# A change to a kernel

A Trainium2 kernel in raw Bass. Each change is traced through the code before it is run; then its result is given, and at the end why.

## The inputs

From the reference program:

~~~python
D_MODEL = 2048
BATCH = 1
SEQ = 256
DEPTH = 1
D_MIX = D_MODEL
D_POOL = D_MIX // 4
D_HYENA = 3 * D_MIX // 8
D_GMLP = D_MIX - D_POOL - D_HYENA
POOL_WINDOWS = (2, 4, 8, 16)
N_POOL_GROUPS = len(POOL_WINDOWS)
POOL_GROUP_DIM = D_POOL // N_POOL_GROUPS
HYENA_GROUP_DIM = 128
N_HYENA_GROUPS = D_HYENA // HYENA_GROUP_DIM
FILTER_BANDS = 16
FILTER_EMB = 1 + 2 * FILTER_BANDS
FILTER_HIDDEN = 64
DECAY_TARGET = 1e-2
FAST_DECAY_PCT = 0.3
SLOW_DECAY_PCT = 1.5
CHUNK = 128
GMLP_HEAD_DIM = 128
N_GMLP_HEADS = D_GMLP // GMLP_HEAD_DIM
D_IN_PROJ = D_POOL + 3 * D_HYENA + 2 * D_GMLP
D_FF = 5632
CONV_WIDTH = 3
RMS_EPS = 1e-6
LN_EPS = 1e-5
N_MIXERS = 4
Q_BLOCK = 128
EPS = 1e-6
FOX_HEADS = 16
FOX_HEAD_DIM = D_MODEL // FOX_HEADS
LRU_WIDTH = 2688
LRU_BLOCKS = 16
LRU_BLOCK_DIM = LRU_WIDTH // LRU_BLOCKS
CONV_WIDTH_2 = 4
LRU_C = 8.0
SB_HEADS = 16
SB_HEAD_DIM = D_MODEL // SB_HEADS
MLSTM_HEADS = 4
MLSTM_QK_DIM = D_MODEL // 2 // MLSTM_HEADS
MLSTM_CHUNK = 64
def setup_inputs(seed=0):
    out = dict(first_inputs(seed))
    for name, value in second_inputs(seed + 1).items():
        if name != "x":
            out[name + "_2"] = value
    return out
def setup_inputs(seed=0):
    import zlib
    import numpy as np
    out = dict(_drawn_inputs(seed))
    spreads = {}
    factors = {'pool_b': 2.668,
     'hy_short_b': 5.814,
     'hy_filt_freq1': 8.0,
     'hy_filt_freq2': 8.0,
     'gm_ln_b': 6.35,
     'ffn_conv_b': 3.434}
    for name, (base, spread) in spreads.items():
        noise = np.random.default_rng([zlib.crc32(name.encode()), seed]).standard_normal(out[name].shape)
        drawn = base * np.exp(spread * noise) if base else spread * noise
        out[name] = __import__('jax').numpy.asarray(drawn.astype(out[name].dtype))
    for name, factor in factors.items():
        out[name] = (out[name] * factor).astype(out[name].dtype)
    return out
~~~

## The kernel

This version passes the check below. Parts that the changes do not touch are left out, as marked.

~~~python
import math
from contextlib import ExitStack
import numpy as np
import concourse.bass as bass
from concourse import mybir
F = mybir.dt.float32
R = mybir.dt.float32r
ALU = mybir.AluOpType
ACT = mybir.ActivationFunctionType
AX = mybir.AxisListType
P = 128
T = 256
D = 2048
KD = D // P
FF = 5632
FF2 = 8192
HY = 768
NH = 16
UN = 8 * 258
RAW = 4
RING = 3
RMS_EPS = 1e-6
LN_EPS = 1e-5
NEG = -1e30
MAGIC = 12582912.0
TWO_PI = (6.28125, 0.0019350051879882812, 3.0199160296e-07)
VW = (D + NH) // 8
COLS = {}
# ... lines 29 to 33 left out
NCOL = _at
IN_GROUPS = []
# ... lines 36 to 41 left out
OUT_ORDER = list(range(4, 10)) + list(range(4)) + list(range(10, KD))
UP_GROUPS = [(kind, j, 256 * j + (FF if kind == "val" else 0)) for j in range(FF // 256) for kind in ("gate", "val")]
_qk = [(kind, j, 256 * j + (D if kind == "k" else 0)) for j in range(8) for kind in ("q", "k")]
_v = [("v", j, 2 * D + VW * j) for j in range(8)]
FOX_GROUPS = _qk[:2] + [_v[7]] + _v[0:4] + _qk[2:] + _v[4:7]
W1_GROUPS = [("w1", j, 256 * j) for j in range(FF2 // 256)]
U_IN = 0
U_OUT = U_IN + 2 * len(IN_GROUPS)
U_UP = U_OUT + KD
U_DOWN = U_UP + 2 * len(UP_GROUPS)
U_FOX = U_DOWN + FF // P
U_FO = U_FOX + 2 * len(FOX_GROUPS)
U_W1 = U_FO + KD
U_W2 = U_W1 + 2 * len(W1_GROUPS)
NU = U_W2 + FF2 // P
def unit_of(g, half):
    return 2 * half + g if g < 2 else 2 * g + half
def group_done(u0, g):
    return u0 + unit_of(g, 1) + 1
SIDE = {
# ... lines 62 to 79 left out
LAST_MIX = (4, 5)
LAST_VALUES = range(9, NH)
CONV = {key: n for n, key in enumerate(
    [(kind, j) for kind, j, _ in IN_GROUPS if kind in ("x1", "v", "x0")] + [(kind, j) for kind, j, _ in UP_GROUPS])}
FOX_PAIR = {}
for _kind, _j, _ in FOX_GROUPS:
    FOX_PAIR[_kind, _j] = (4, 5) if (_kind, _j) == ("v", 7) else (0, 1) if (len(FOX_PAIR) - (len(FOX_PAIR) > 2)) % 2 == 0 else (2, 3)
V_ORDER = {7: 0, 0: 1, 1: 2, 2: 3, 3: 4, 4: 5, 5: 6, 6: 7}
POOLED = (0, 5, 11, 18, 26)
VALUES_V = (*[10] * 8, 12, 12, 14, 14, 16, 16, 16, 14)
ROWS = ((U_OUT, KD, (3, 1, 2, 0)), (U_DOWN, FF // P, (1, 0, 2, 3)), (U_FO, KD, (3, 0, 1, 2)), (U_W2, FF2 // P, (1, 0, 2, 3)))
ROW0 = (0, 16, 60, 76)
BANKS = ((4, 5), (6, 7), (0, 1), (2, 3))
QS = [(j, h) for j in range(4) for h in range(2)]
QS_LAST = [(j, h) for h in range(2) for j in range(4)]
def row_slot(stage, k):
    return (k - ROWS[stage][1]) % 16
def two_block_program(nc, A, out, cum):
    with ExitStack() as ctx:
        def sb(name, shape, dt=F):
            return ctx.enter_context(nc.sbuf_tensor(name, shape, dt))
        def sem(name):
            return ctx.enter_context(nc.semaphore(name))
# ... lines 103 to 106 left out
        hhi, hlo = hh[:, :, 0:T], hh[:, :, T:2 * T]
        X = sb("X", [P, KD, T])
        M = sb("M", [P, 18560])
        cols = sb("cols", [P, NCOL])
        ident = sb("ident", [P, P])
        st = sb("st", [P, 80])
        onesr = sb("ones", [P, P], R)
        ones = onesr[:, :].bitcast(F)
        rb = sb("rb", [P, T])
        edge = sb("edge", [P, 64])
        bank = [ctx.enter_context(nc.psum_tensor(f"bank{i}", [P, 512], F)) for i in range(8)]
        def view(a, n, *shape):
            v = M[:, a:a + n]
            if len(shape) == 2:
                v = v.rearrange("p (a b) -> p a b", a=shape[0])
            return v
        def col(name, i, p=P):
            return cols[0:p, COLS[name] + i:COLS[name] + i + 1]
        def piece(q):
            return X[:, 2 * q:2 * q + 2, :].rearrange("p c t -> p (c t)")
        actT = view(0, 4096, 16, T)
        CS = view(4096, 1024)
        Cf, Sf = CS[:, 0:T], CS[:, T:2 * T]
        Cb, Sb = (CS[:, a:a + T].rearrange("p (m t) -> p m t", m=2) for a in (512, 768))
        FT = view(2560, 512)
# ... lines 132 to 150 left out
        Xt = Xf.rearrange("p (h f) -> p h f", h=2)
        V = Xf[:, 0:1536].rearrange("p (h c) -> p h c", h=2)
# ... lines 153 to 166 left out
        PT = view(12032, 3840, 10, 384)
# ... lines 168 to 185 left out
        SS = [st[:, a:a + n] for a, n in ((0, 2), (2, 2), (4, 2), (48, 8), (6, 2), (56, 8))]
        SS0 = (0, 2, 4, 6, 14, 16)
        DROP = [(view(0, D), view(D, D)), (view(4096, D), view(6144, D)), (view(4096, D), view(6144, D)),
# ... lines 189 to 202 left out
        s_hx, s_lx, s_sqx = (sem(n) for n in ("s_hx", "s_lx", "s_sqx"))
        s_var, s_root, s_rcp = (sem(n) for n in ("s_var", "s_root", "s_rcp"))
        s_ss, s_red, s_rr, s_dg, s_bc, s_rb = (sem(n) for n in ("s_ss", "s_red", "s_rr", "s_dg", "s_bc", "s_rb"))
        s_gainf, s_gain1, s_gain3, s_xt, s_xg, s_yg = (sem(n) for n in ("s_gainf", "s_gain1", "s_gain3", "s_xt", "s_xg", "s_yg"))
# ... lines 207 to 213 left out
        s_ahi, s_alo, s_row, s_xsum = (sem(n) for n in ("s_ahi", "s_alo", "s_row", "s_xsum"))
# ... lines 215 to 217 left out
        s_xres, s_m2, s_part, s_ty, s_tx, s_fd = (sem(n) for n in ("s_xres", "s_m2", "s_part", "s_ty", "s_tx", "s_fd"))
# ... lines 219 to 227 left out
                c = groups[g][2]
                units.append((w[1024 * half:1024 * half + 1024, c:c + n].rearrange("(k p) c -> p k c", p=P), 8, n))
        assert len(units) == NU
        def row_done(stage, q):
            return (s_row, 7 * stage + q + 1) if q < 7 or stage == 3 else (s_unit, ROWS[stage][0] + ROWS[stage][1])
        def row_input(stage, c):
            if stage == 0:
                return (s_pd, c + 1) if c < 4 else (s_idftd, 3 * (c - 4) + 3) if c < 10 else (s_mixd, c - 9)
            return ((s_fact, c + 1), (s_pvt, c + 1), (s_m2, c + 1))[stage - 1]
        def hycols(blk):
            return [col("hyw", w * 18 + blk) for w in range(3)], col("hyb", blk)
        def ffcols(blk):
            return [col("ffw", w * 88 + blk) for w in range(3)], col("ffb", blk)
        def conv_tiles(kind, j, n):
            if kind == "x1":
                return (*hycols(6 + 2 * j + n), cx[:, n, :], actT[:, n, :])
            if kind == "v":
                return (*hycols(12 + 2 * j + n), cx[:, 2 + n, :], actT[:, 2 + n, :])
            if kind == "x0":
                return (*hycols(2 * j + n), actT[:, 4 + 2 * j + n, :], actT[:, 2 * (j % 2) + n, :])
            if kind == "gate":
                return (*ffcols(2 * j + n), fg[:, 2 * (j % 2) + n, :], fs[n])
            return (*ffcols(44 + 2 * j + n), fv[:, n, :], fs[2 + n])
        def sync(e):
            def load(i):
                src, k, n = units[i]
                dst = raw[i % RAW][:, 0:k * n]
                if k > 1:
                    dst = dst.rearrange("p (k c) -> p k c", k=k)
                if i >= RAW:
                    e.wait_ge(s_lo, i - RAW + 1)
                e.dma_start(dst, src).then_inc(s_raw[i % RAW], 16)
            src = units[0][0]
            for m in range(4):
                e.dma_start(raw[0][:, 512 * m:512 * m + 512].rearrange("p (k c) -> p k c", k=2), src[:, 2 * m:2 * m + 2, :]).then_inc(
                    s_w0[m] if m < 3 else s_raw[0], 16)
            load(1)
# ... lines 265 to 272 left out
            for q, (j, h) in enumerate(QS_LAST[:7]):
                e.wait_ge(s_fd, q + 1)
                e.dma_start(out[:, h, 512 * j:512 * j + 512], Xt[:, h, 512 * j:512 * j + 512]).then_inc(s_outd, 16)
            e.wait_ge(s_outd, 7 * 16)
            e.wait_ge(s_outp, 16)
        def gpsimd(e):
            e.memset(ones, 1.0).then_inc(s_ones, 1)
            e.wait_ge(s_raw[1], 16)
            e.dma_start(ident[:, :], A["ident"]).then_inc(s_id, 16)
            for dst, src in ((fe[0:33, :], A["feat"]), (f1, A["filt"])):
                e.dma_start(dst, src).then_inc(s_feat, 16)
            e.wait_ge(s_unit, 3)
            for dst, src in ((w3, A["w3"]), (CS, A["cs"])):
                e.dma_start(dst, src).then_inc(s_const, 16)
            e.dma_start(decay, A["decay"][:, :, 0:384]).then_inc(s_decay, 16)
            e.wait_ge(s_lx, 16)
            e.wait_ge(s_sqx, 2)
            e.dma_start(FT, A["ft"]).then_inc(s_ft, 16)
            e.dma_start(skips, A["skip_row"]).then_inc(s_ft, 16)
            e.wait_ge(s_unit, 7)
            for dst, src in ((lng, A["gm_ln_g"].partition_broadcast(P)), (lnb, A["gm_ln_b"].partition_broadcast(P)), (wsT, A["gm_w_sT"])):
                e.dma_start(dst, src).then_inc(s_ln, 16)
            e.wait_ge(s_f3d, 9)
            e.dma_start(decay, A["decay"][:, :, 384:768]).then_inc(s_decay, 16)
# ... lines 297 to 311 left out
            e.wait_ge(s_napp, 4)
            e.dma_start(Xt, A["xt"]).then_inc(s_again, 16)
            e.wait_ge(s_unit, U_UP)
            e.dma_start(gfr, A["gf_row"].partition_broadcast(P)).then_inc(s_gainf, 16)
            e.wait_ge(s_xg, 2)
            e.wait_ge(s_unit, U_FOX + 4)
            for dst, src in ((tri, A["tri"]), (msk, A["mask"]), (fb2t, A["fox_b2"])):
                e.dma_start(dst, src).then_inc(s_fox, 16)
            e.wait_ge(s_cumd, 1)
            e.dma_start(cum[:, :], cT).then_inc(s_cdram, 16)
# ... lines 322 to 338 left out
        def scalar(e):
            done = [0]
            def split(upto):
                while done[0] <= min(upto, NU - 1):
                    i = done[0]
                    n = units[i][1] * units[i][2]
                    e.wait_ge(s_raw[i % RAW], 16 * (i // RAW + 1))
                    if i >= RING:
                        e.wait_ge(s_unit, i - RING + 1)
                    e.activation(whi[i % RING][:, 0:n], raw[i % RAW][:, 0:n], ACT.Copy).then_inc(s_hi, 1)
                    done[0] += 1
            def sqrt_table():
                e.activation(st[:, 40:41], ones[:, 0:1], ACT.Sqrt)
            def high(q, gname):
                for c in (2 * q, 2 * q + 1):
                    e.activation(hhi[:, c, :], X[:, c, :], ACT.Copy, scale=col(gname, c)).then_inc(s_hx, 1)
            def square_sum(stage, q, src, at):
                if SS0[stage] + q > 1:
                    e.wait_ge(s_ss, SS0[stage] + q - 1)
                e.activation(DROP[stage][q % 2], src, ACT.Square, accum_out=SS[stage][:, at:at + 1]).then_inc(s_ss, 1)
            def turned(stage, j, gname):
                for i in range(4):
                    c = 4 * j + i
                    if i % 2 == 0:
                        e.wait_ge(s_xt, 8 * stage + 2 * j + i // 2 + 1)
                    e.activation(hhi[:, c, :], bank[4 + 2 * (j % 2) + i // 2][:, i % 2 * T:i % 2 * T + T], ACT.Copy,
                                 scale=col(gname, c)).then_inc(s_hx, 1)
            def root(n, dst):
                e.wait_ge(s_var, n)
                e.activation(dst, dst, ACT.Sqrt).then_inc(s_root, 1)
            def input_high(stage, k):
                u0, n, _ = ROWS[stage]
                if k >= n:
                    return
                c = OUT_ORDER[k] if stage == 0 else k
                e.wait_ge(*row_input(stage, c))
                e.wait_ge(s_unit, u0 - 1 if k < 3 else u0 if k < 16 else u0 + k - 15)
                src = (actT, fact, actT, mact)[stage]
                e.activation(hhi[:, row_slot(stage, k), :], src[:, c, :], ACT.Copy).then_inc(s_ahi, 1)
            def small_terms(b, dst):
                return e.activation(dst, bank[b][:, T:2 * T], ACT.Copy)
            def middle_tap(kind, j, pair, done):
                cg = CONV[kind, j]
                e.wait_ge(s_unit, done)
                if cg >= 2:
                    e.wait_ge(s_cv2, 4 * cg - 4)
                for n in range(2):
                    small_terms(pair + n, conv_tiles(kind, j, n)[3]).then_inc(s_cvs, 1)
                if cg == 0:
                    split(4)
                    sine(0)
                for n in range(2):
# ... lines 391 to 396 left out
                    elif kind == "val" and j:
                        e.wait_ge(s_fact, 2 * j)
                    e.activation(dst, src, ACT.Identity, bias=bias, scale=ws[1]).then_inc(s_cv1, 1)
            def sine(n):
                e.wait_ge(s_fa, n + 1)
                p = 64 + 64 * n
                e.activation((fe if n else fh)[0:p, :], fa[0:p, :], ACT.Sin).then_inc(s_sin, 1)
            def values(h):
                b = 4 + h % 2 if h < 8 else 4 + h % 4
                e.wait_ge(s_pv, h + 1)
                e.activation(actT[:, h, :], bank[b][:, 0:T], ACT.Copy).then_inc(s_pvt, 1)
            def side(i):
                for what, n in SIDE.get(i, ()):
# ... lines 410 to 420 left out
                    elif what == "filter4":
                        for jj, dst in enumerate((kA, kB)):
                            e.wait_ge(s_f4, 4 * n + jj + 1)
                            e.activation(dst[:, 1, n * 384:n * 384 + 384], bank[4 + jj][:, 0:384], ACT.Copy).then_inc(s_f4e, 1)
                    elif what == "idft":
                        e.wait_ge(s_idft, n + 1)
# ... lines 427 to 482 left out
            def group(i, ahead=True):
                split(i + 2)
                side(i)
                split(i + 3)
                side(i + 1)
                if ahead:
                    split(i + 4)
            def rows(stage):
                u0, n, _ = ROWS[stage]
                for k in range(n - 1):
                    split(u0 + k + 2)
                    input_high(stage, k + 3)
            def joined(stage, gname):
                last = ROWS[stage][0] + ROWS[stage][1] - 1
                split(last + 2)
                sqrt_table()
                turned(stage, 0, gname)
                turned(stage, 1, gname)
                split(last + 3)
                turned(stage, 2, gname)
                turned(stage, 3, gname)
                e.wait_ge(s_xsum, 8 * stage + 8)
                for h in range(2):
                    square_sum(stage, h, Xt[:, h, :], h)
# ... lines 507 to 594 left out
            for g in range(len(W1_GROUPS)):
                i, b = U_W1 + 2 * g, 2 * (g % 3)
                group(i, ahead=g != len(W1_GROUPS) - 1)
                e.wait_ge(s_unit, group_done(U_W1, g))
                for n in range(2):
                    small_terms(b + n, mact[:, 2 * g + n, :]).then_inc(s_ms, 1)
            rows(3)
            sqrt_table()
            for q, (j, h) in enumerate(QS_LAST):
                e.wait_ge(*row_done(3, q))
                square_sum(5, q, bank[BANKS[j][h]][:, :], q)
                if j == 3:
                    e.wait_ge(s_ss, SS0[5] + q + 1)
                    e.wait_ge(s_part, 2 * h + 2)
                    e.activation(r_t[:, h:h + 1], SS[5][:, q:q + 1], ACT.Sqrt, bias=part[:, h:h + 1], scale=1.0 / D).then_inc(s_root, 1)
            x = Xt[:, 1, 1536:D]
            e.wait_ge(s_ty, 1)
            e.activation(x, bank[BANKS[0][0]][:, :], ACT.Copy).then_inc(s_tx, 1)
            e.wait_ge(s_tx, 1)
            e.dma_start(out[:, 1, 1536:D], x).then_inc(s_outp, 16)
        def vector(e):
            done = [0]
            def split(upto):
                while done[0] <= min(upto, NU - 1):
                    i = done[0]
                    n = units[i][1] * units[i][2]
                    e.wait_ge(s_hi, i + 1)
                    e.tensor_tensor(wlo[i % RING][:, 0:n], raw[i % RAW][:, 0:n], whi[i % RING][:, 0:n].bitcast(F), ALU.subtract).then_inc(s_lo, 1)
                    done[0] += 1
            lows = [0]
            def low(q, gname):
                for c in (2 * q, 2 * q + 1):
                    lows[0] += 1
                    e.wait_ge(s_hx, lows[0])
                    e.scalar_tensor_tensor(hlo[:, c, :], X[:, c, :], col(gname, c), hhi[:, c, :].bitcast(F), ALU.mult, ALU.subtract).then_inc(s_lx, 1)
            def turned(j, gname):
                for i in range(4):
                    c = 4 * j + i
                    lows[0] += 1
                    e.wait_ge(s_hx, lows[0] + 1 - i % 2)
                    e.scalar_tensor_tensor(hlo[:, c, :], bank[4 + 2 * (j % 2) + i // 2][:, i % 2 * T:i % 2 * T + T], col(gname, c),
                                           hhi[:, c, :].bitcast(F), ALU.mult, ALU.subtract).then_inc(s_lx, 1)
            reds = [0]
            def reduced(stage, dst):
                reds[0] += 1
                e.wait_ge(s_ss, SS0[stage] + 8)
                e.tensor_reduce(dst, SS[stage].rearrange("p (h j) -> p h j", h=2), AX.X, ALU.add).then_inc(s_red, 1)
                e.wait_ge(s_red, reds[0])
            dgs = [0]
            def diagonal(r):
                for h in range(2):
                    e.tensor_scalar(dg[:, h, :], ident[:, :], r[:, h:h + 1], None, ALU.mult).then_inc(s_dg, 1)
            def spread_out(n):
                e.wait_ge(s_bc, n)
                e.tensor_copy(rb[:, :], bank[7][:, 0:T]).then_inc(s_rb, 1)
                e.wait_ge(s_rb, n)
            def root(n, sums, scale, eps, dst):
                e.tensor_scalar(dst, sums, scale, eps, ALU.mult, ALU.add).then_inc(s_var, 1)
                e.wait_ge(s_root, n)
                e.reciprocal(dst, dst).then_inc(s_rcp, 1)
            inputs = [0]
            def input_low(stage, k):
                u0, n, _ = ROWS[stage]
                if k >= n:
                    return
                c = OUT_ORDER[k] if stage == 0 else k
                inputs[0] += 1
                src = (actT, fact, actT, mact)[stage]
                e.wait_ge(s_ahi, inputs[0])
                e.tensor_tensor(hlo[:, row_slot(stage, k), :], src[:, c, :], hhi[:, row_slot(stage, k), :].bitcast(F), ALU.subtract).then_inc(s_alo, 1)
            def conv(kind, j, pair, done):
                cg = CONV[kind, j]
                tiles = [conv_tiles(kind, j, n) for n in range(2)]
# ... lines 668 to 670 left out
                for n in range(2):
                    e.wait_ge(s_cvs, 2 * cg + n + 1)
                    e.tensor_tensor(tiles[n][3], bank[pair + n][:, 0:T], tiles[n][3], ALU.add).then_inc(s_cv0, 1)
                if cg == 0:
                    split(4)
# ... lines 676 to 679 left out
                for n, (ws, bias, dst, src) in enumerate(tiles):
                    e.wait_ge(s_cv1, 2 * cg + n + 1)
                    e.scalar_tensor_tensor(dst[:, 1:T], src[:, 0:T - 1], ws[0], dst[:, 1:T], ALU.mult, ALU.add).then_inc(s_cv2, 1)
                for n, (ws, bias, dst, src) in enumerate(tiles):
                    e.wait_ge(s_cv2, 4 * cg + n + 1)
                    e.scalar_tensor_tensor(dst[:, 0:T - 1], src[:, 1:T], ws[2], dst[:, 0:T - 1], ALU.mult, ALU.add).then_inc(s_cv2, 1)
            def sine(layer):
                at, p = 6 * layer, 64 + 64 * layer
                a, k = fa[0:p, :], fn[0:p, :]
                e.wait_ge(s_fmm, layer + 1)
                e.tensor_scalar(a, bank[4 + layer][0:p, 0:T], col("filt", 2 * layer, p), col("filt", 2 * layer + 1, p), ALU.add, ALU.mult).then_inc(s_sine, 1)
                e.wait_ge(s_sine, at + 1)
                e.tensor_scalar(k, a, 1.0 / (2 * math.pi), MAGIC, ALU.mult, ALU.add).then_inc(s_sine, 1)
                e.wait_ge(s_sine, at + 2)
                e.tensor_scalar(k, k, -MAGIC, None, ALU.add).then_inc(s_sine, 1)
                for n, c in enumerate(TWO_PI):
                    e.wait_ge(s_sine, at + 3 + n)
# ... lines 697 to 715 left out
            def filter4(n):
                s = slice(n * 384, n * 384 + 384)
                for jj, k in enumerate((kA, kB)):
                    odd = bank[6 + jj][:, 0:384]
                    e.wait_ge(s_f4, 4 * n + 2 + jj + 1)
                    e.wait_ge(s_f4e, 2 * n + jj + 1)
                    e.tensor_tensor(k[:, 0, s], odd, k[:, 1, s], ALU.add).then_inc(s_f4s, 1)
                    e.wait_ge(s_f4s, 4 * n + 2 * jj + 1)
                    if jj:
                        e.tensor_tensor(k[:, 1, s], odd, k[:, 1, s], ALU.subtract).then_inc(s_f4s, 1)
                    else:
                        e.tensor_tensor(k[:, 1, s], k[:, 1, s], odd, ALU.subtract).then_inc(s_f4s, 1)
            def dft(i):
                m, n = i // 2, i % 2
                bA, bB, s = 4 + 2 * n, 5 + 2 * n, slice(n * 384, n * 384 + 384)
                e.wait_ge(s_dft, i + 1)
                if m:
                    e.wait_ge(s_pq, 2 * (i - 2) + 2)
                e.tensor_tensor(Pq[:, m, s], bank[bA][:, 0:384], kA[:, m, s], ALU.mult).then_inc(s_dftd, 1)
                e.tensor_tensor(tmp[:, 2 * n, :], bank[bB][:, 0:384], kB[:, m, s], ALU.mult).then_inc(s_dftd, 1)
                e.tensor_tensor(Qq[:, m, s], bank[bA][:, 0:384], kB[:, m, s], ALU.mult).then_inc(s_dftd, 1)
                e.tensor_tensor(tmp[:, 2 * n + 1, :], bank[bB][:, 0:384], kA[:, m, s], ALU.mult).then_inc(s_dftd, 1)
            def idft(j):
                even, odd = bank[4 + j % 4][:, 0:P], z[:, j, P:T]
                e.wait_ge(s_odd, j + 1)
                e.tensor_tensor(z[:, j, P - 1::-1], even, odd, ALU.subtract).then_inc(s_idftd, 1)
                e.wait_ge(s_idftd, 3 * j + 1)
                e.tensor_tensor(odd, even, odd, ALU.add).then_inc(s_idftd, 1)
                e.wait_ge(s_idftd, 3 * j + 2)
                e.wait_ge(s_cv2, 4 * CONV["x0", j // 2] + 4)
                e.tensor_tensor(actT[:, 4 + j, :], actT[:, 4 + j, :], z[:, j, :], ALU.mult).then_inc(s_idftd, 1)
            def mix(j):
                e.wait_ge(s_mix, j + 1)
                e.wait_ge(s_bs, 16)
                if j >= 2:
                    e.wait_ge(s_mixd, j - 1)
                e.tensor_tensor(mb[:, j % 2, :].rearrange("p (n q) -> p n q", n=2), bank[4 + j % 4][:, 0:T].rearrange("p (n q) -> p n q", n=2),
                                bsb[:, j * P:j * P + P].unsqueeze(1).to_broadcast([P, 2, P]), ALU.add).then_inc(s_mixb, 1)
                e.wait_ge(s_mixb, j + 1)
                e.wait_ge(s_gelu, j + 1)
                e.tensor_tensor(actT[:, 10 + j, :], mb[:, j % 2, :], actT[:, 10 + j, :], ALU.mult).then_inc(s_mixd, 1)
            def pool_out(n):
                e.wait_ge(s_unit, U_IN + 2 * (12 + n // 2) + 2)
                for m in (0, 1):
                    a0 = pp[:, 3 * m, 16:16 + T]
                    e.wait_ge(s_pgs, n + m + 1)
                    e.tensor_tensor(a0, bank[n + m][:, 0:T], a0, ALU.add).then_inc(s_pe, 1)
# ... lines 763 to 822 left out
            def sums():
                e.wait_ge(s_cum, 2)
                e.tensor_scalar(cT, bank[5][0:16, 0:T], -1.0, None, ALU.mult).then_inc(s_cumd, 1)
                e.wait_ge(s_cum, 6)
                e.tensor_copy(ctok.rearrange("p (h c) -> p h c", h=2),
                              bank[4][:, 0:64].rearrange("p (h c) -> p h c", h=2)[:, :, 0:NH]).then_inc(s_cumd, 1)
# ... lines 829 to 844 left out
            def divide(h):
                s = Sx[:, h % 4, :]
                sm = st[:, 26 + 2 * (h % 2):28 + 2 * (h % 2)]
                e.wait_ge(s_ex, 2 * h + 2)
                e.reciprocal(sm, sm).then_inc(s_dv, 1)
                e.wait_ge(s_dv, 3 * h + 1)
                e.tensor_scalar(s[:, 0:P], s[:, 0:P], sm[:, 0:1], None, ALU.mult).then_inc(s_dv, 1)
                e.tensor_scalar(s[:, P:384], s[:, P:384], sm[:, 1:2], None, ALU.mult).then_inc(s_dv, 1)
# ... lines 853 to 933 left out
            def group(i, ahead=True):
                split(i + 2)
                side(i)
                split(i + 3)
                side(i + 1)
                if ahead:
                    split(i + 4)
            def rows(stage):
                u0, n, _ = ROWS[stage]
                for k in range(n - 1):
                    split(u0 + k + 2)
                    input_low(stage, k + 3)
            def joined(stage, gname):
                def added(q):
                    j, h = QS[q]
                    x = Xt[:, h, 512 * j:512 * j + 512]
                    e.wait_ge(*row_done(stage, q))
                    e.tensor_tensor(x, bank[BANKS[j][h]][:, :], x, ALU.add).then_inc(s_xsum, 1)
# ... lines 952 to 1019 left out
            def out_of_psum(kind, j, done):
                e.wait_ge(s_unit, done)
                at = 4 * j + (2 if kind == "k" else 0)
                tiles = [qk[:, 4 * (j % 2) + n + (2 if kind == "k" else 0), :] for n in range(2)]
                for n, b in enumerate(FOX_PAIR[kind, j]):
                    e.wait_ge(s_qks, at + n + 1)
                    e.tensor_tensor(tiles[n], bank[b][:, 0:T], tiles[n], ALU.add).then_inc(s_qk0, 1)
                for n in range(2):
                    e.wait_ge(s_qk0, at + n + 1)
                    e.scalar_tensor_tensor(tiles[n], tiles[n], P ** -0.5 if kind == "q" else 1.0, rb[:, :], ALU.mult, ALU.mult).then_inc(s_qk, 1)
# ... lines 1030 to 1041 left out
            def gained(stage, q, y, g):
                j, h = (QS if stage == 3 else QS_LAST)[q]
                e.wait_ge(s_ss, SS0[stage] + q + 1)
                e.tensor_tensor(y[:, h, 512 * j:512 * j + 512], bank[BANKS[j][h]][:, :], g[:, 512 * j:512 * j + 512], ALU.mult).then_inc(s_yg, 1)
            def behind_attention(q):
                j, h = QS[q]
                x = Xt[:, h, 512 * j:512 * j + 512]
                e.wait_ge(s_yg, q + 1)
                e.scalar_tensor_tensor(x, ytok[:, h, 512 * j:512 * j + 512], r_y[:, h:h + 1], x, ALU.mult, ALU.add).then_inc(s_xres, 1)
# ... lines 1051 to 1085 left out
            def three_chunks(h):
                p = part[:, h:h + 1]
                e.wait_ge(s_ss, SS0[5] + 4 * h + 3)
                e.tensor_reduce(p, SS[5][:, 4 * h:4 * h + 3], AX.X, ALU.add).then_inc(s_part, 1)
                e.wait_ge(s_part, 2 * h + 1)
                e.scalar_tensor_tensor(p, p, 1.0 / D, v_2[:, h:h + 1], ALU.mult, ALU.add).then_inc(s_part, 1)
            def last_root(h):
                e.wait_ge(s_root, 8 + h)
                e.reciprocal(r_t[:, h:h + 1], r_t[:, h:h + 1]).then_inc(s_rcp, 1)
                e.wait_ge(s_rcp, 8 + h)
            def result(q):
                j, h = QS_LAST[q]
                x = Xt[:, h, 512 * j:512 * j + 512]
                e.wait_ge(s_yg, 8 + q + 1)
                e.scalar_tensor_tensor(x, ytail[:, h, 512 * j:512 * j + 512], r_t[:, h:h + 1], x, ALU.mult, ALU.add).then_inc(s_fd, 1)
# ... lines 1101 to 1111 left out
            result(3)
            gained(5, 7, ytail, g3r)
            last_root(1)
            e.tensor_scalar(dg[:, 0, :], ident[:, :], r_t[:, 1:2], None, ALU.mult).then_inc(s_dg, 1)
            for q in range(4, 7):
                result(q)
        def tensor(e):
            def turn(stage, j):
                e.wait_ge(*((s_xsum, 8 * stage + 2 * j + 2) if stage < 2 else (s_xres, 2 * j + 2)))
                if j >= 2:
                    e.wait_ge(s_lx, 16 * (stage + 1) + 4 * (j - 1))
                for i in range(4):
                    c = 4 * j + i
                    for h in range(2):
                        at = i % 2 * T + h * P
                        t = e.transpose(bank[4 + 2 * (j % 2) + i // 2][:, at:at + P], Xt[:, h, c * P:c * P + P], ident[:, :])
                    if i % 2:
                        t.then_inc(s_xt, 1)
            def spread(n):
                e.wait_ge(s_dg, 2 * n)
                e.matmul(bank[7][:, 0:T], ones, dg[:, :, :].rearrange("p h t -> p (h t)"), start=True, stop=True).then_inc(s_bc, 1)
            def values(h):
                b = 4 + h % 2 if h < 8 else 4 + h % 4
                p = PT[:, h % 2 if h < 8 else h - 6, :]
                c = slice(h * P, h * P + P)
                e.wait_ge(s_pt, h + 1)
                e.wait_ge(s_v, VALUES_V[h])
                if h >= 12:
                    e.wait_ge(s_pvt, h - 3)
                e.matmul(bank[b][:, 0:P], vt[:, 0, c], p[:, 0:P], start=True, stop=True)
                e.matmul(bank[b][:, P:T], vt[:, 0, c], p[:, P:T], start=True, stop=False)
                e.matmul(bank[b][:, P:T], vt[:, 1, c], p[:, T:384], start=False, stop=True).then_inc(s_pv, 1)
            def mix(j):
                b = 4 + j % 4
                e.wait_ge(*((s_pd, j + 1) if j < 4 else (s_mixb, j - 3)))
                if j == 0:
                    e.wait_ge(s_napp, 4)
                    e.wait_ge(s_ln, 48)
                for n in range(2):
                    t = e.matmul(bank[b][:, n * P:n * P + P], V[:, n, j * P:j * P + P], wsT[:, j, :], start=True, stop=True)
                t.then_inc(s_mix, 1)
# ... lines 1153 to 1166 left out
            def side(i):
                for what, n in SIDE.get(i, ()):
                    if what == "spread":
                        spread(1)
                    elif what == "up_r_out":
                        e.wait_ge(s_lx, 32)
                        spread(2)
                    elif what == "both_r_out":
                        e.wait_ge(s_lx, 48)
                        spread(3)
                    elif what == "filter1":
# ... lines 1178 to 1194 left out
                    elif what == "filter4":
                        e.wait_ge(s_f3d, 9 * n + 9)
                        e.wait_ge(s_ft, 32)
                        for m in range(2):
                            for jj, (src, cm) in enumerate(((2, Ck), (0, Sk))):
                                e.matmul(bank[4 + 2 * m + jj][:, 0:384], cm[:, m, :], tmp[:, src + m, :], start=True, stop=True).then_inc(s_f4, 1)
                    elif what == "z_turn":
                        e.wait_ge(s_z, 12)
# ... lines 1203 to 1215 left out
                    elif what == "idft":
# ... lines 1217 to 1222 left out
                        e.matmul(bank[b][:, P:T], Qq[:, 0, s], Sb[:, 0, :], start=True, stop=False)
                        e.matmul(bank[b][:, P:T], Qq[:, 1, s], Sb[:, 1, :], start=False, stop=True).then_inc(s_idft, 1)
                    elif what == "pool_mix":
                        e.wait_ge(s_pg, POOLED[n + 1])
# ... lines 1227 to 1241 left out
                    elif what == "turn":
                        e.wait_ge(s_dv, 3 * n + 3)
                        if n >= 2:
                            e.wait_ge(s_pt, n - 1)
                        for i in range(3):
                            t = e.transpose(bank[6 + n % 2][:, i * P:i * P + P], Sx[:, n % 4, i * P:i * P + P], ident[:, :])
                        t.then_inc(s_tp, 1)
                    elif what == "values":
                        values(n)
            def unit(u, half, pair, free, flow, lows=None, cw=256, turns=()):
                wh = whi[u % RING][:, 0:8 * cw].rearrange("p (k c) -> p k c", k=8)
                wl = wlo[u % RING][:, 0:8 * cw].rearrange("p (k c) -> p k c", k=8)
                if u:
                    e.wait_ge(s_hi, u + 1)
                for k in range(8):
                    kk = half * 8 + k
                    if u == 0:
                        e.wait_ge(*((s_hi0, k // 2 + 1) if k < 6 else (s_hi, 1)))
                    if lows is not None:
                        e.wait_ge(s_lx, lows + kk + 1)
                    for n, b in enumerate(pair):
                        s = slice(n * P, n * P + P)
                        if kk == 0 and free[n]:
                            e.wait_ge(*free[n])
                        if flow == "w":
                            e.matmul(bank[b][:, :], wh[:, k, s], hh[:, kk, :], start=kk == 0, stop=False)
                        else:
                            o = bank[b][:, 0:cw]
                            e.matmul(o, hhi[:, kk, s], wh[:, k, :], start=kk == 0, stop=False)
                            e.matmul(o, hlo[:, kk, s], wh[:, k, :], start=False, stop=False)
                for stage, j in turns:
                    turn(stage, j)
                if u:
                    e.wait_ge(s_lo, u + 1)
                for k in range(8):
                    kk = half * 8 + k
                    if u == 0:
                        e.wait_ge(*((s_lo0, k // 2 + 1) if k < 6 else (s_lo, 1)))
                    for n, b in enumerate(pair):
                        s = slice(n * P, n * P + P)
                        if flow == "w":
                            t = e.matmul(bank[b][:, T:2 * T], wl[:, k, s], hhi[:, kk, :], start=False, stop=kk == KD - 1)
                        else:
                            t = e.matmul(bank[b][:, 0:cw], hhi[:, kk, s], wl[:, k, :], start=False, stop=kk == KD - 1)
                t.then_inc(s_unit, 1)
                side(u)
            def groups(u0, n):
                for i in range(2 * n):
                    yield (u0 + i, *((i % 2, i // 2) if i < 4 else (i // 2, i % 2)))
            def rows(stage, free):
                u0, n, order = ROWS[stage]
                for k in range(n if stage < 3 else n - 3):
                    u, s = u0 + k, row_slot(stage, k)
                    wh, wl = whi[u % RING], wlo[u % RING]
                    e.wait_ge(s_hi, u + 1)
                    e.wait_ge(s_alo, ROW0[stage] + k + 1)
                    if k < n - 1:
                        for j in order if k == 0 else range(4):
                            for h, b in enumerate(BANKS[j]):
                                if k == 0 and free[b]:
                                    e.wait_ge(*free[b])
                                e.matmul(bank[b][:, :], hhi[:, s, h * P:h * P + P], wh[:, 512 * j:512 * j + 512], start=k == 0, stop=False)
                                e.matmul(bank[b][:, :], hlo[:, s, h * P:h * P + P], wh[:, 512 * j:512 * j + 512], start=False, stop=False)
                        e.wait_ge(s_lo, u + 1)
                        for j in range(4):
                            for h, b in enumerate(BANKS[j]):
                                t = e.matmul(bank[b][:, :], hhi[:, s, h * P:h * P + P], wl[:, 512 * j:512 * j + 512], start=False, stop=False)
                        t.then_inc(s_unit, 1)
                        continue
                    e.wait_ge(s_lo, u + 1)
                    for j in range(4):
                        c = slice(512 * j, 512 * j + 512)
                        for h, b in enumerate(BANKS[j]):
                            o, tok = bank[b][:, :], slice(h * P, h * P + P)
                            e.matmul(o, hhi[:, s, tok], wh[:, c], start=False, stop=False)
                            e.matmul(o, hlo[:, s, tok], wh[:, c], start=False, stop=False)
                            e.matmul(o, hhi[:, s, tok], wl[:, c], start=False, stop=True).then_inc(s_unit if (j, h) == (3, 1) else s_row, 1)
                        if stage < 2 and j >= 2:
                            turn(stage, j - 2)
            def last_rows():
                def three(k, j, h, done=False):
                    u, s, c, o, tok = U_W2 + k, row_slot(3, k), slice(512 * j, 512 * j + 512), bank[BANKS[j][h]][:, :], slice(h * P, h * P + P)
                    e.matmul(o, hhi[:, s, tok], whi[u % RING][:, c], start=False, stop=False)
                    e.matmul(o, hlo[:, s, tok], whi[u % RING][:, c], start=False, stop=False)
                    e.wait_ge(s_lo, u + 1)
                    t = e.matmul(o, hhi[:, s, tok], wlo[u % RING][:, c], start=False, stop=done)
                    if done:
                        t.then_inc(s_row, 1)
                n = FF2 // P
                e.wait_ge(s_hi, NU - 2)
                e.wait_ge(s_alo, ROW0[3] + n - 2)
                for j in range(4):
                    three(n - 3, j, 0)
                e.wait_ge(s_hi, NU - 1)
                e.wait_ge(s_alo, ROW0[3] + n - 1)
                three(n - 2, 0, 0)
                three(n - 2, 1, 0)
                e.wait_ge(s_hi, NU)
                e.wait_ge(s_alo, ROW0[3] + n)
                three(n - 1, 0, 0, True)
                three(n - 1, 1, 0, True)
                for j in (2, 3):
                    three(n - 2, j, 0)
                    three(n - 1, j, 0, True)
                for j in range(4):
                    three(n - 3, j, 1)
                    three(n - 2, j, 1)
                    three(n - 1, j, 1, True)
                o = bank[BANKS[0][0]][:, :]
                e.wait_ge(s_yg, 8 + 1)
                e.matmul(o, ident[:, :], Xt[:, 1, 1536:D], start=True, stop=False)
                e.wait_ge(s_yg, 8 + 8)
                e.wait_ge(s_dg, 7)
                e.matmul(o, dg[:, 0, :], ytail[:, 1, 1536:D], start=False, stop=True).then_inc(s_ty, 1)
            def in_free(g, n):
                if g < 2:
                    return None
                kind, j, _ = IN_GROUPS[g - 2]
                if kind in ("x1", "v", "x0"):
                    return s_cv0, 2 * CONV[kind, j] + n + 1
                if kind == "gv":
                    return s_gv, 2 * j + n + 1
                if kind == "gu":
                    return s_gu, 2 * j + n + 1
                return s_pe, 2 * j + n + 1
# ... lines 1367 to 1374 left out
            rows(0, [in_free(18, 0), in_free(18, 1), in_free(17, 0), in_free(17, 1), (s_mixb, 5), (s_mixb, 6), (s_mixb, 3), (s_mixb, 4)])
            def up_free(g, n):
                if g >= 3:
                    return s_cv0, 2 * CONV[UP_GROUPS[g - 3][0:2]] + n + 1
                return ((s_xsum, 5 + n), (s_xsum, 7 + n), (s_lx, 28))[g]
            for u, g, half in groups(U_UP, len(UP_GROUPS)):
                b = 2 * (g % 3)
                unit(u, half, (b, b + 1), [up_free(g, n) for n in range(2)], "w", 16 if g == 0 else None)
                if u == U_UP:
                    turn(0, 2)
                    turn(0, 3)
            n_up = len(UP_GROUPS)
            rows(1, [up_free(n_up + 1, 0), up_free(n_up + 1, 1), up_free(n_up + 2, 0), up_free(n_up + 2, 1), up_free(n_up, 0), up_free(n_up, 1),
                     None, (s_rb, 2)])
            def fox_free(g, n):
                pair = FOX_PAIR[FOX_GROUPS[g][:2]]
                before = [x for x in FOX_GROUPS[:g] if FOX_PAIR[x[:2]] == pair]
                if not before:
                    return (s_xsum, 8 + 5 + pair[n]) if pair[n] < 4 else (s_lx, 44)
                kind, j, _ = before[-1]
                return (s_v, 2 * V_ORDER[j] + n + 1) if kind == "v" else (s_qk0, 4 * j + (2 if kind == "k" else 0) + n + 1)
            for u, g, half in groups(U_FOX, len(FOX_GROUPS)):
                kind, j, _ = FOX_GROUPS[g]
                unit(u, half, FOX_PAIR[kind, j], [fox_free(g, n) for n in range(2)], "h" if kind == "v" else "w",
                     32 if g == 0 else None, VW if kind == "v" else 256)
                if u == U_FOX:
                    turn(1, 2)
                    turn(1, 3)
            for h in LAST_VALUES:
                values(h)
            rows(2, [(s_v, 15), (s_v, 16), (s_v, 13), (s_v, 14), *[(s_pvt, h + 1) for h in (12, 13, 14, 15)]])
            e.wait_ge(s_yg, 1)
            for _ in range(12):
                e.matmul(bank[BANKS[0][0]][:, :], onesr[:, :], hh[:, KD - 1, :], start=True, stop=True)
            turn(2, 0)
            turn(2, 1)
            def w1_free(g, n):
                if g >= 3:
                    return s_relu, 2 * (g - 3) + n + 1
                return ((s_yg, 5 + n), (s_yg, 7 + n), (s_lx, 60))[g]
            n_w1 = len(W1_GROUPS)
            for u, g, half in groups(U_W1, n_w1):
                b = 2 * (g % 3)
                unit(u, half, (b, b + 1), [w1_free(g, n) for n in range(2)], "w", 48 if g == 0 else None,
                     turns=((2, 2), (2, 3)) if u == U_W1 + 1 else ())
            rows(3, [w1_free(n_w1 + 1, 0), w1_free(n_w1 + 1, 1), w1_free(n_w1 + 2, 0), w1_free(n_w1 + 2, 1), w1_free(n_w1, 0), w1_free(n_w1, 1),
                     None, None])
            last_rows()
        block = ctx.enter_context(nc.Block())
        block.sync(sync)
        block.gpsimd(gpsimd)
        block.scalar(scalar)
        block.vector(vector)
        block.tensor(tensor)
# ... lines 1429 to 1442 left out
    def rows(m):
        return m.reshape(2, P, -1).transpose(1, 0, 2)
# ... lines 1445 to 1464 left out
def kernel(**inputs):
# ... lines 1466 to 1468 left out
    def cols(a):
        return np.asarray(a).reshape(-1, P).T
# ... lines 1471 to 1498 left out
    for name, a in arrays.items():
        feeds["in_" + name] = np.ascontiguousarray(a)
        aps[name] = nc.dram_tensor("in_" + name, a.shape, mybir.dt.from_np(a.dtype), kind="ExternalInput").ap()
    out = nc.dram_tensor("out_0", (P, 2, D), F, kind="ExternalOutput").ap()
    cum = nc.dram_tensor("cum", (NH, T), F, kind="Internal").ap()
# ... lines 1504 to 1507 left out
~~~

## The check

Each version is built for the chip and then run in the instruction-level simulator with its race detector on. The run must end, and the outputs must be finite and agree with the reference within bounds. A version can fail by a data race, a semaphore race, a deadlock, NaN or inf, wrong values, a read of memory that it has not written, or a refusal by the build. The simulator fills memory that was never written with NaN and refuses most reads of bytes that still belong to an earlier tile.

## Change 1, to the kernel above

~~~diff
--- before.py
+++ after.py
@@ -114,7 +114,9 @@
         ones = onesr[:, :].bitcast(F)
         rb = sb("rb", [P, T])
         edge = sb("edge", [P, 64])
-        bank = [ctx.enter_context(nc.psum_tensor(f"bank{i}", [P, 512], F)) for i in range(8)]
+        bank = [ctx.enter_context(nc.psum_tensor(f"bank{i}", [P, 512], F)) for i in range(4)]
+        two = [ctx.enter_context(nc.psum_tensor(f"bank{i}{i + 1}", [P, 1024], F)) for i in (4, 6)]
+        bank += [t[:, n:n + 512] for t in two for n in (0, 512)]
         def view(a, n, *shape):
             v = M[:, a:a + n]
             if len(shape) == 2:
@@ -234,6 +236,10 @@
             if stage == 0:
                 return (s_pd, c + 1) if c < 4 else (s_idftd, 3 * (c - 4) + 3) if c < 10 else (s_mixd, c - 9)
             return ((s_fact, c + 1), (s_pvt, c + 1), (s_m2, c + 1))[stage - 1]
+        def turned_tile(j, i):
+            return two[j % 2][:, :].rearrange("p (h i t) -> p i h t", h=2, i=4)[:, i]
+        def by_half(a):
+            return a.rearrange("p (h t) -> p h t", h=2)
         def hycols(blk):
             return [col("hyw", w * 18 + blk) for w in range(3)], col("hyb", blk)
         def ffcols(blk):
@@ -360,9 +366,12 @@
                 for i in range(4):
                     c = 4 * j + i
                     if i % 2 == 0:
-                        e.wait_ge(s_xt, 8 * stage + 2 * j + i // 2 + 1)
-                    e.activation(hhi[:, c, :], bank[4 + 2 * (j % 2) + i // 2][:, i % 2 * T:i % 2 * T + T], ACT.Copy,
-                                 scale=col(gname, c)).then_inc(s_hx, 1)
+                        e.wait_ge(s_xt, 8 * stage + (2 * j + i // 2 + 1 if j < 2 else 5 + j))
+                    if j < 2:
+                        dst, src = hhi[:, c, :], bank[4 + 2 * (j % 2) + i // 2][:, i % 2 * T:i % 2 * T + T]
+                    else:
+                        dst, src = by_half(hhi[:, c, :]), turned_tile(j, i)
+                    e.activation(dst, src, ACT.Copy, scale=col(gname, c)).then_inc(s_hx, 1)
             def root(n, dst):
                 e.wait_ge(s_var, n)
                 e.activation(dst, dst, ACT.Sqrt).then_inc(s_root, 1)
@@ -631,9 +640,13 @@
                 for i in range(4):
                     c = 4 * j + i
                     lows[0] += 1
-                    e.wait_ge(s_hx, lows[0] + 1 - i % 2)
-                    e.scalar_tensor_tensor(hlo[:, c, :], bank[4 + 2 * (j % 2) + i // 2][:, i % 2 * T:i % 2 * T + T], col(gname, c),
-                                           hhi[:, c, :].bitcast(F), ALU.mult, ALU.subtract).then_inc(s_lx, 1)
+                    if j < 2:
+                        e.wait_ge(s_hx, lows[0] + 1 - i % 2)
+                        dst, src, high = hlo[:, c, :], bank[4 + 2 * (j % 2) + i // 2][:, i % 2 * T:i % 2 * T + T], hhi[:, c, :]
+                    else:
+                        e.wait_ge(s_hx, lows[0] + 3 - i)
+                        dst, src, high = by_half(hlo[:, c, :]), turned_tile(j, i), by_half(hhi[:, c, :])
+                    e.scalar_tensor_tensor(dst, src, col(gname, c), high.bitcast(F), ALU.mult, ALU.subtract).then_inc(s_lx, 1)
             reds = [0]
             def reduced(stage, dst):
                 reds[0] += 1
@@ -1118,14 +1131,26 @@
         def tensor(e):
             def turn(stage, j):
                 e.wait_ge(*((s_xsum, 8 * stage + 2 * j + 2) if stage < 2 else (s_xres, 2 * j + 2)))
-                if j >= 2:
-                    e.wait_ge(s_lx, 16 * (stage + 1) + 4 * (j - 1))
                 for i in range(4):
                     c = 4 * j + i
                     for h in range(2):
                         at = i % 2 * T + h * P
                         t = e.transpose(bank[4 + 2 * (j % 2) + i // 2][:, at:at + P], Xt[:, h, c * P:c * P + P], ident[:, :])
                     if i % 2:
+                        t.then_inc(s_xt, 1)
+            def turn_two(stage):
+                for n in range(2):
+                    for j in (2, 3):
+                        if n == 0:
+                            e.wait_ge(*((s_xsum, 8 * stage + 2 * j + 2) if stage < 2 else (s_xres, 2 * j + 2)))
+                            e.wait_ge(s_lx, 16 * (stage + 1) + 4 * (j - 1))
+                        else:
+                            e.wait_ge(s_xt, 8 * stage + 3 + j)
+                        for i in range(4):
+                            c = 4 * j + i
+                            for u in range(2):
+                                h, r, at = (u + n) % 2, slice(64 * u, 64 * u + 64), i * P + 64 * u
+                                t = e.transpose(bank[4 + 2 * (j % 2) + h][:, at:at + 64], Xt[r, h, c * P:c * P + P], ident[r, r])
                         t.then_inc(s_xt, 1)
             def spread(n):
                 e.wait_ge(s_dg, 2 * n)
@@ -1248,7 +1273,7 @@
                         t.then_inc(s_tp, 1)
                     elif what == "values":
                         values(n)
-            def unit(u, half, pair, free, flow, lows=None, cw=256, turns=()):
+            def unit(u, half, pair, free, flow, lows=None, cw=256, turns=False):
                 wh = whi[u % RING][:, 0:8 * cw].rearrange("p (k c) -> p k c", k=8)
                 wl = wlo[u % RING][:, 0:8 * cw].rearrange("p (k c) -> p k c", k=8)
                 if u:
@@ -1269,8 +1294,8 @@
                             o = bank[b][:, 0:cw]
                             e.matmul(o, hhi[:, kk, s], wh[:, k, :], start=kk == 0, stop=False)
                             e.matmul(o, hlo[:, kk, s], wh[:, k, :], start=False, stop=False)
-                for stage, j in turns:
-                    turn(stage, j)
+                if turns:
+                    turn_two(2)
                 if u:
                     e.wait_ge(s_lo, u + 1)
                 for k in range(8):
@@ -1381,8 +1406,7 @@
                 b = 2 * (g % 3)
                 unit(u, half, (b, b + 1), [up_free(g, n) for n in range(2)], "w", 16 if g == 0 else None)
                 if u == U_UP:
-                    turn(0, 2)
-                    turn(0, 3)
+                    turn_two(0)
             n_up = len(UP_GROUPS)
             rows(1, [up_free(n_up + 1, 0), up_free(n_up + 1, 1), up_free(n_up + 2, 0), up_free(n_up + 2, 1), up_free(n_up, 0), up_free(n_up, 1),
                      None, (s_rb, 2)])
@@ -1398,8 +1422,7 @@
                 unit(u, half, FOX_PAIR[kind, j], [fox_free(g, n) for n in range(2)], "h" if kind == "v" else "w",
                      32 if g == 0 else None, VW if kind == "v" else 256)
                 if u == U_FOX:
-                    turn(1, 2)
-                    turn(1, 3)
+                    turn_two(1)
             for h in LAST_VALUES:
                 values(h)
             rows(2, [(s_v, 15), (s_v, 16), (s_v, 13), (s_v, 14), *[(s_pvt, h + 1) for h in (12, 13, 14, 15)]])
@@ -1416,7 +1439,7 @@
             for u, g, half in groups(U_W1, n_w1):
                 b = 2 * (g % 3)
                 unit(u, half, (b, b + 1), [w1_free(g, n) for n in range(2)], "w", 48 if g == 0 else None,
-                     turns=((2, 2), (2, 3)) if u == U_W1 + 1 else ())
+                     turns=u == U_W1 + 1)
             rows(3, [w1_free(n_w1 + 1, 0), w1_free(n_w1 + 1, 1), w1_free(n_w1 + 2, 0), w1_free(n_w1 + 2, 1), w1_free(n_w1, 0), w1_free(n_w1, 1),
                      None, None])
             last_rows()
~~~

### Trace

1. The diff in order.
   - Banks 4 to 7: four one-bank tensors remain, plus `two`, a pair of [128, 1024] fp32 PSUM tensors. `bank[4..7]` become slices of it.
   - `turned_tile` gives a [128, 2, 128] view over a bank pair; `by_half` splits 256 columns in two.
   - Scalar `turned`: for j ≥ 2, new `s_xt` targets and two-bank reads.
   - Vector `turned`: for j ≥ 2, a new `s_hx` target and the same reads.
   - Tensor `turn`: loses its `s_lx` wait. New `turn_two(stage)` does j = 2, 3 with 64-row transposes.
   - `unit(..., turns=...)` becomes a flag, and the three call sites now call `turn_two`.

2. PSUM space and names. Four tensors take 2 KiB per partition and two take 4 KiB, so 4·2 + 2·4 = 16 KiB, exactly the eight banks. The bank-sized items come first, so `two[0]` starts at 8 KiB and `two[1]` at 12 KiB, both on bank edges. `bank[5] = two[0][:, 512:1024]` is one whole bank. Printed uses such as `bank[4 + layer][0:p, 0:T]` and `bank[b][:, :]` only slice, and the kernel slices views the same way in `actT[:, n, :]`. No matmul output crosses a bank: the largest is 512 columns.

3. Does every output column get the right tokens? `h, r, at = (u + n) % 2, slice(64 * u, 64 * u + 64), i * P + 64 * u`.
   - n=0, u=0: h=0, tokens 0–63, bank 4 for j=2, columns 128i to 128i+63.
   - n=0, u=1: h=1, tokens 64–127, bank 5, columns 128i+64 to 128i+127.
   - n=1, u=0: h=1, tokens 0–63, bank 5, columns 128i onward.
   - n=1, u=1: h=0, tokens 64–127, bank 4, columns 128i+64 onward.
   
   Four [128, 64] pieces fill both halves of chunk i. For i=3, u=1, columns 448–511 end the bank. `turned_tile` reads address 512h + 128i + t, the same layout; `by_half` writes at 128h + t, the old token order in `hhi`. The arithmetic agrees.

4. Are the operands legal? `Xt[r, h, ...]` and `ident[r, r]` both start at partition 0 or both at 64, with 64 rows; the diagonal block is itself an identity. The contraction is 64, the output [128, 64]. The Trainium skill's tensor engine page allows row positions 0/32/64/96 matched to the operand start. The vector op has one PSUM tensor input and one SBUF input. A read spanning two banks is allowed by the advanced-details page ("reading multiple PSUM banks with single instruction").

5. Can two row tiles write one bank at once? The PSUM page of the Trainium skill warns that different row tiles must not access the same bank together. Within one (n, j), u=0 always goes to one bank and u=1 to the other: 4 and 5 for n=0, 5 and 4 for n=1. Within one `turn_two` call, bank 4 changes row tile only between n=0 and n=1. There the line is `e.wait_ge(s_xt, 8 * stage + 3 + j)`. The next step counts whether it suffices.

6. `s_xt` counts. `turn` adds two for j=0 and two for j=1: 8·stage+4. In `turn_two`, `t.then_inc(s_xt, 1)` sits after the i loop, once per (n, j): (0,2) gives 5, (0,3) gives 6, (1,2) gives 7, (1,3) gives 8. The n=1 waits are 5 for j=2 and 6 for j=3, exactly the pass that wrote those banks. The increment sits on the last u=1 transpose; the tensor engine page says matmuls complete in program order, packed row tiles included, so the u=0 ones have finished. The stage total stays 8, so stage 1 starts at 8 and stage 2 at 16. All increments come from one queue.

7. Scalar targets: `5 + j` gives 7 for j=2 and 8 for j=3, after both passes over that pair. j=0 keeps 1, 2 and j=1 keeps 3, 4. While scalar reads banks 4, 5, the tensor engine writes 6, 7. No early read.

8. Could scalar and vector now meet in a bank, since each read spans two? Vector waits `lows[0] + 3 - i` after its own increment: with base b, that is b+4 for i=0, 1, 2 and 3 alike. All four scalar copies of j end before the first vector read. Scalar then goes on to j=3 in banks 6, 7 while vector reads 4, 5. At j=1 to j=2, scalar's j=2 needs `s_xt` 7, which follows pass (0,3), which waits for all of j=1's `s_lx`. Separated.

9. Reuse of banks by the transposes. The wait removed from `turn` reappears: `16 * (stage + 1) + 4 * (j - 1)`, stage 0: 20 for j=2 and 24 for j=3. Each `s_lx` implies its `s_hx`, so both readers of j=0 and j=1 are finished. Remaining `turn` calls have j = 0, 1 only: in `rows` through `turn(stage, j - 2)`, and `turn(2, 0)`, `turn(2, 1)`.

10. Release afterwards. Group 2 takes banks 4, 5 at `s_lx` 28, 44 and 60, each base + 12, when vector has finished j=2 completely. The two-bank reads of i=0..3 are all inside that count. `spread(2)` and `spread(3)` on bank 7 wait for 32 and 48.

11. Does the longer dependency make a cycle? Scalar's j=2 now also needs pass (0,3), hence `s_xsum` 8·stage+8 or `s_xres` 8. Before `turn_two(0)`, unit `U_UP` needs `s_xsum` 5, 6 and `s_lx` 17 to 24, all from turned 0 and 1. A cycle would need vector's `turned(2)` queued ahead of `added(7)` or `behind_attention(7)`. The remaining vector bodies of `joined` and the stage-2 sequence are left out, so this order cannot be read. Printed neighbours show no dependence of those adds on j=2: `added` waits only on row completion, and `behind_attention` on `s_yg`.

12. Stage 2 in mid-unit: `turn_two(2)` runs between high and low parts of `U_W1 + 1`, whose group g=1 accumulates in banks 2, 3. The transposes touch 4 to 7, so the start flag clears no open group. Its `s_lx` needs, 52 and 56, were already met by unit `U_W1` waiting up to 48+8.

13. Xt bytes read by the second pass: token halves were written by the adds counted in `s_xsum` or `s_xres`, awaited in the n=0 pass on the same queue. The (h, 512j) pieces cover both h: 2j+2 is 6 for j=2, 8 for j=3.

14. Weighing: nothing printed gives a fault. The riskiest access is the n=1 pass writing banks that the other row tile wrote in n=0, closed by `e.wait_ge(s_xt, 8 * stage + 3 + j)`. The remaining doubt is the unseen vector order in step 11. A pass is expected.

Verdict before the run: it passes the check (chance of passing: 82 in 100).

### Result

The version passed the check. It also gave the right result on a Trainium2 chip.

## Why change 1 passed

A near version failed with a data race:

~~~text
PsumBankConflict: PSUM bank conflict (core 0): PE WRITE(bank45) and the earlier PE WRITE(bank45) both use PSUM bank 5, partitions 0-31, and nothing orders them: the earlier instruction is PE instruction #1735 and engine PE is only synchronized with PE instructions through #1695. PSUM collision: two Tensor Engine matmuls from different row tiles (stationary operands at SBUF partitions 64 and 0, tiling mode 64x128) write the same PSUM bank quadrant (partitions 0-127 and 0-127) without ordering. The PE array runs different row tiles of one tiling mode concurrently; on trn2 this is NRT error 1004 (PSUM_COLLISION) at 4 or more fp32 columns per matmul and silently wrong sums at 1-2 columns.
[cut]
~~~

From that version to this one (the hunks that bear on the fault; 6 others are left out):

~~~diff
--- before.py
+++ after.py
@@ -1132,14 +1132,5 @@
             def turn(stage, j):
                 e.wait_ge(*((s_xsum, 8 * stage + 2 * j + 2) if stage < 2 else (s_xres, 2 * j + 2)))
-                if j >= 2:
-                    e.wait_ge(s_lx, 16 * (stage + 1) + 4 * (j - 1))
-                for n in range(2) if j >= 2 else ():
-                    for i in range(4):
-                        c = 4 * j + i
-                        for u in range(2):
-                            h, r, at = (u + n) % 2, slice(64 * u, 64 * u + 64), i * P + 64 * u
-                            t = e.transpose(bank[4 + 2 * (j % 2) + h][:, at:at + 64], Xt[r, h, c * P:c * P + P], ident[r, r])
-                    t.then_inc(s_xt, 1)
-                for i in range(4) if j < 2 else ():
+                for i in range(4):
                     c = 4 * j + i
                     for h in range(2):
@@ -1147,4 +1138,18 @@
                         t = e.transpose(bank[4 + 2 * (j % 2) + i // 2][:, at:at + P], Xt[:, h, c * P:c * P + P], ident[:, :])
                     if i % 2:
+                        t.then_inc(s_xt, 1)
+            def turn_two(stage):
+                for n in range(2):
+                    for j in (2, 3):
+                        if n == 0:
+                            e.wait_ge(*((s_xsum, 8 * stage + 2 * j + 2) if stage < 2 else (s_xres, 2 * j + 2)))
+                            e.wait_ge(s_lx, 16 * (stage + 1) + 4 * (j - 1))
+                        else:
+                            e.wait_ge(s_xt, 8 * stage + 3 + j)
+                        for i in range(4):
+                            c = 4 * j + i
+                            for u in range(2):
+                                h, r, at = (u + n) % 2, slice(64 * u, 64 * u + 64), i * P + 64 * u
+                                t = e.transpose(bank[4 + 2 * (j % 2) + h][:, at:at + 64], Xt[r, h, c * P:c * P + P], ident[r, r])
                         t.then_inc(s_xt, 1)
             def spread(n):
~~~

The easiest place to break was the row-tile swap. In the n=0 pass, bank 5 receives `Xt[64:128, 1, ...]`, with its operands at partition 64. In the n=1 pass the same bank receives `Xt[0:64, 1, ...]`, at partition 0. Bank 4 swaps the other way. For j=3, bank 6 goes as bank 4 does and bank 7 as bank 5 does.

The deciding rule is in the message and on the Trainium skill's PSUM page: different row tiles of one tiling mode must not write one bank × quadrant at the same time, and software must order them. The tensor engine's queue order is not enough, because row tiles run concurrently.

Two things keep it right. Within a pass, u=0 and u=1 always go to different banks. Between passes stands `e.wait_ge(s_xt, 8 * stage + 3 + j)`: 5 for j=2 and 6 for j=3 at stage 0, which are the counts given by passes (0,2) and (0,3).

The near version ran n=0 and n=1 for one j back to back. It incremented `s_xt` after each pass but had no tensor-engine wait between them. Its message names two PE writes to `bank45`, bank 5, with stationary operands at partitions 64 and 0. That is likely the n=0, u=1 write followed by the n=1, u=0 write. In `turn_two` the pass for the other j also sits between, so the wait may cost little time; that was not measured.

The trace in hindsight. The forecast was right. Steps 5 and 6 decided it: they found the bank changing row tile between n=0 and n=1, and counted the wait of 5 or 6 against the increments of passes (0,2) and (0,3). The near run's message confirms that risk.

One phrase of step 11 is wrong: only `s_lx` 17 to 24 come from `turned` 0 and 1, while `s_xsum` 5 and 6 are raised by `added`. This does not change its argument.

Step 11 rested on left-out vector lines of `joined` and the stage-2 sequence. The pass settles its doubt about a cycle. The two-bank reads of steps 4 and 8 gave the right result on the chip as well.

To carry over. When transposes or matmuls are cut into row tiles, list which bank each row tile writes. Where a bank × quadrant passes from one row tile to another of the same tiling mode, look for a wait on the earlier writes or an explicit drain, since the tensor engine's queue order alone does not separate them.
